# A change to a kernel

A Trainium2 kernel in raw Bass. Each change is traced through the code before it is run; then its result is given, and at the end why.

## The inputs

From the reference program:

~~~python
D_MODEL = 1024
BATCH = 1
SEQ = 256
DEPTH = 2
F32 = jnp.float32
PLE_DIM = 256
EPS = 1e-6
NEG = -1e30
TINY = 1e-30
SSD_W = D_MODEL
SSD_HEAD_DIM = 64
SSD_H = SSD_W // SSD_HEAD_DIM
SSD_G = 2
SSD_HG = SSD_H // SSD_G
SSD_N = 128
SSD_CONV = 5
SSD_XBC = SSD_W + 2 * SSD_G * SSD_N
SSD_CHUNK = 64
HG_W = D_MODEL
HG_HEAD_DIM = 128
HG_H = HG_W // HG_HEAD_DIM
HG_CHUNK = 16
ML_W = D_MODEL
ML_HEAD_DIM = 128
ML_H = ML_W // ML_HEAD_DIM
ML_CHUNK = 64
N_BRANCH = 3
D_FF = 2816
FFN_CONV = 3
IN_SIZES = (SSD_W, SSD_XBC, 2 * SSD_H,
            HG_W, 2 * HG_W, HG_W, HG_W,
            ML_W, ML_W, ML_W, 2 * ML_H, 2 * ML_H, ML_W,
            N_BRANCH * D_MODEL)
N_IN = sum(IN_SIZES)
DEPTH_2 = 1
MIX_WIDTH = D_MODEL
ATTN_WIDTH = MIX_WIDTH // 2
POOL_WIDTH = MIX_WIDTH - ATTN_WIDTH
N_DIFF_HEADS = 4
DIFF_HEAD_DIM = ATTN_WIDTH // (2 * N_DIFF_HEADS)
DIFF_VALUE_DIM = 2 * DIFF_HEAD_DIM
ROT_DIM = DIFF_HEAD_DIM // 4
ROPE_THETA = 500000.0
Q_BLOCK = 128
TOP_K_IN_GROUP = 2
def setup_inputs(seed=0):
    out = dict(first_inputs(seed))
    for name, value in second_inputs(seed + 1).items():
        if name != "x":
            out[name + "_2"] = value
    return out
def setup_inputs(seed=0):
    import zlib
    import numpy as np
    out = dict(_drawn_inputs(seed))
    spreads = {}
    factors = {'ssd_d': 6.849,
     'ssd_norm_g': 3.826,
     'hg_lb_raw': 5.278,
     'hg_norm_g': 6.539,
     'ml_i_bias': 8.0,
     'ml_norm_g': 7.413,
     'norm_ffn_g': 2.998,
     'ffn_conv_b': 3.005,
     'norm1_g_2': 8.0,
     'lambda_q1_2': 8.0,
     'lambda_k1_2': 8.0,
     'lambda_q2_2': 3.501,
     'lambda_k2_2': 8.0,
     'subln_g_2': 8.0,
     'pool_scale_2': 4.29,
     'norm2_g_2': 6.824,
     'b_router_group_2': 8.0,
     'b_router_expert_2': 8.0,
     'final_g_2': 2.957}
    for name, (base, spread) in spreads.items():
        noise = np.random.default_rng([zlib.crc32(name.encode()), seed]).standard_normal(out[name].shape)
        drawn = base * np.exp(spread * noise) if base else spread * noise
        out[name] = jnp.asarray(drawn.astype(out[name].dtype))
    for name, factor in factors.items():
        out[name] = (out[name] * factor).astype(out[name].dtype)
    return out
~~~

## The kernel

This version passes the check below. Parts that the changes do not touch are left out, as marked.

~~~python
from contextlib import ExitStack
import numpy as np
import concourse.bass as bass
from concourse import mybir
F32 = mybir.dt.float32
U32 = mybir.dt.uint32
F32R = mybir.dt.float32r
I32 = mybir.dt.int32
ONE_BITS = 0x3F800000
ALU = mybir.AluOpType
ACT = mybir.ActivationFunctionType
AX_X = mybir.AxisListType.X
P = 128
D = 1024
S = 256
KC = D // P
T = S // P
DEPTH = 2
EPS = 1e-6
NEG = -1e30
TINY = 1e-30
LN_FLOOR = 2.0 ** -60
# ... lines 23 to 29 stand in the diff
RING = 4
ERING = 6
GBANKS = 3
KINDS = (["rows"] + ["z"] * 4 + ["xbc"] * 6 + ["hf"] * 8 + ["hq"] * 4 + ["hi"] * 4 + ["hg"] * 4
# ... lines 34 to 36 left out
OF = {k: KINDS.index(k) for k in dict.fromkeys(KINDS)}
PAIRS1 = 3
ADA1 = len(KINDS)
KINDS = KINDS + ["ada"] * (2 * PAIRS1)
UNITS = len(KINDS)
def unit_order():
    out, mk, bh, o = [ADA1, ADA1 + 1], OF["mk"], OF["bh"], OF["out"]
    ple = OF["ple"]
# ... lines 45 to 53 stand in the diff
    return out
ORDER = unit_order()
POS = {n: at for at, n in enumerate(ORDER)}
# ... lines 57 to 59 left out
        kind = KINDS[n]
# ... lines 61 to 74 left out
USE, USES = bank_uses()
EARLY = [n for n, kind in enumerate(KINDS) if kind in ("z", "xbc", "hf", "hq", "hi", "hg")]
MID = [n for n, kind in enumerate(KINDS) if kind in ("gh", "gm", "bh", "bm", "out")][2:]
SPLIT = EARLY + MID + [n for n, kind in enumerate(KINDS) if kind in ("up", "down")]
SPLITS = len(SPLIT)
NTH_SPLIT = {n: i for i, n in enumerate(SPLIT)}
# ... lines 81 to 103 left out
ADA_FIRST = 6
WIN2 = ADA_FIRST
# ... lines 106 to 174 left out
    def __init__(self, sem, per_layer, credit=0):
        self.sem, self.per, self.credit = sem, per_layer, credit
    def at(self, lay, n):
        return lay * self.per + (self.credit + n)
class Steps:
    def __init__(self, eng, sem):
        self.eng, self.sem, self.n = eng, sem, 0
    def done(self, ins):
        ins.then_inc(self.sem, 1)
        self.n += 1
    def wait(self, back=0):
        self.eng.wait_ge(self.sem, self.n - back)
def program(nc, stream, par_d, con_d, x_d, par2_d, con2_d, out, upto=None):
    ctx = ExitStack()
    with ctx:
# ... lines 190 to 196 left out
        as_r, at = {}, 0
        for name, first, n in (("hidden_low", 0, 50), ("weights_and_u_split", 58, 40), ("hidden_and_weights_high", 102, 28)):
# ... lines 199 to 216 left out
        rstd = sb("rstd", [P, 2, 2, S])
        small = sb("small", [P, 256])
        rowt = sb("rowt", [EXPERTS, S])
        mod = sb("mod", [P, 80])
        eps = sb("eps", [P, 1])
# ... lines 222 to 224 left out
        def chunks(at, n):
            return arena[:, at:at + n, :]
# ... lines 227 to 231 left out
        def flat(at, n):
            return arena[:, at:at + n, :].rearrange("p c s -> p (c s)")
# ... lines 234 to 238 left out
        HE = (8, 16)
        HATT = 24
        MQ, MK, MO, MERGED = 106, 114, 66, 122
        MVT, ME, MA, HSUM, GH, GM = 32, (51, 54), (82, 85), 98, 88, 8
        HID, FT, PLE, PLG = 8, (98, 100), 42, 50
        WHI, UHI, HIDHI = (58, 66, 74), 82, 102
        WHI1, ULO1 = (106, 114, 122), 90
        WHI2, UHI2, YHHI, YMHI, MGHI = (0, 42, 74), 16, 24, 114, 24
        SQ = 106
        Q2, K2, V2, U2, V2T, O2, P2 = 0, 4, 8, 12, 16, 20, 24
        PADA, PADB, EA, WA, WAT, RD = 28, 33, (38, 42), (46, 48), (50, 52), 54
# ... lines 250 to 256 left out
        G, A = banks[:GBANKS], banks[GBANKS:]
# ... lines 258 to 267 left out
        hsum = flat(HSUM, 8).rearrange("p (i a e) -> p i a e", i=T, a=8)
# ... lines 269 to 291 left out
        def p2(name, i=0, n=1):
            at = PAR2[name]
            return flat(PAR2_AT, 3)[:, at + i:at + i + n]
        def signal(name, per_layer, credit=0):
            return Signal(sem(name), per_layer, credit)
# ... lines 297 to 299 left out
        dve_step, act_step, eps_set = sem("dve_step"), sem("act_step"), sem("eps_set")
        unit_done = signal("unit_done", UNITS)
        freed = [signal(f"bank{i}_read", USES_PER_BANK) for i in range(GBANKS)]
        center = signal("center_taps_done", 6 + 22)
        sq_ready = signal("squares_ready", 8)
# ... lines 305 to 310 stand in the diff
        sp_abs = signal("softplus_abs", 1)
# ... lines 312 to 336 left out
        yrs = signal("ssd_rstd_ready", 1)
        ys_fin = signal("ssd_branch_ready", 1)
        hsig = signal("hg_sigmoids_ready", 2)
        hsilu = signal("hg_silus_ready", 1)
        hclamp = signal("hg_forget_clamped", 2)
# ... lines 342 to 348 left out
        ho_ok = signal("hg_sums_ready", 4)
# ... lines 350 to 356 stand in the diff
        mqk = signal("ml_qk_ready", ML_H)
        marg = signal("ml_arguments_ready", ML_H)
        mexp = signal("ml_decays_ready", ML_H)
# ... lines 360 to 370 stand in the diff
        silu_ok = signal("ffn_silu_ready", 22)
        whi_ok = signal("weights_high_ready", SPLITS)
        wlo_ok = signal("weights_low_ready", SPLITS)
        uhi_ok = signal("u_high_ready", 24)
        ulo_ok = signal("u_low_ready", 6)
# ... lines 376 to 388 left out
        o2_sq, o2_ss, o2_rs, o2_fin = sem("diff_squares"), sem("diff_square_sums"), sem("diff_rstd"), sem("diff_out")
# ... lines 390 to 394 left out
        gate_ok, hide_ok, y2_fin = sem("expert_gate"), sem("expert_hidden"), sem("x_final")
# ... lines 396 to 424 left out
        def evac(lay, unit):
            k = USE[unit]
            s = freed[k % GBANKS]
            return s.sem, s.at(lay, k // GBANKS + 1)
        def last(kind):
            return OF[kind] + KINDS.count(kind) - 1
# ... lines 431 to 436 stand in the diff
        for i in range(22):
# ... lines 438 to 448 left out
            if i == 1:
                sched.append(("xs_turn", 0))
            if i == 2:
                sched.append(("cb", 0))
# ... lines 453 to 464 stand in the diff
            if 0 <= k - 1 < HSTEPS:
                sched.append(("hgB", k - 1))
            if 0 <= k - 2 < HSTEPS:
                sched.append(("hgC", k - 2))
            if 1 <= k <= 5:
# ... lines 470 to 501 stand in the diff
            if 1 <= i < 23:
                sched.append(("hid", i - 1))
# ... lines 504 to 589 left out
        def _(pe):
# ... lines 591 to 596 stand in the diff
                sub = (n - OF["down"]) % 3 if kind == "down" else 0
                if n in NTH_SPLIT:
                    pe.wait_ge(whi_ok.sem, whi_ok.at(lay, NTH_SPLIT[n] + 1))
# ... lines 600 to 656 left out
                elif n in NTH_SPLIT:
                    ks = min(KC, FC - KC * sub) if kind == "down" else KC
                    whi, wlo = (x.rearrange("p (k m) -> p k m", k=KC) for x in (high(n), ring_r[:, POS[n] % RING, :]))
                    if kind == "up":
                        xhi, xlo = chunks_r(UHI, KC), u_r
                    elif kind == "down":
                        xhi, xlo = (chunks_r(at + KC * sub, ks) for at in (HIDHI, HID))
                    elif kind in HILO:
                        xhi, xlo = (chunks_r(at, KC) for at in HILO[kind])
                    elif kind in ("gh", "gm"):
                        xhi, xlo = chunks_r(UHI2, KC), u_r
                    else:
# ... lines 669 to 682 stand in the diff
                    for c in range(2):
                        for k in range(ks):
                            mm = pe.matmul(bank[:, c * S:(c + 1) * S], wlo[:, k, c * P:(c + 1) * P], xhi[:, k, :],
# ... lines 686 to 711 left out
            def item(kind, k, lay):
# ... lines 713 to 836 left out
                elif kind == "mlB":
# ... lines 838 to 844 stand in the diff
# ... lines 845 to 848 left out
                elif kind == "mlC":
# ... lines 850 to 853 left out
                    for t, d, parts in ((0, 0, ((0, 0),)), (0, 1, ((256, 0), (512, 1))),
                                        (1, 0, ((128, 0), (384, 1))), (1, 1, ((640, 1),))):
                        for n, (at, i) in enumerate(parts):
                            mm = pe.matmul(A[3 + t][:, d * 129:(d + 1) * 129], w[:, at:at + P], mvtok[:, i, k, :],
# ... lines 858 to 865 stand in the diff
# ... lines 866 to 872 left out
            def gemm2(m, x):
# ... lines 874 to 876 left out
# ... lines 877 to 882 stand in the diff
# ... lines 883 to 906 left out
# ... lines 907 to 913 stand in the diff
                    n = m - WIN2 - 5
# ... lines 915 to 983 left out
            for m in range(WOUT2, ROUTER):
                gemm2(m, chunks(O2, KC))
# ... lines 986 to 997 stand in the diff
# ... lines 998 to 1178 left out
        def _(act):
            st = Steps(act, act_step)
            def unit(lay, n):
# ... lines 1182 to 1207 left out
                elif kind in ("xbc", "up"):
# ... lines 1209 to 1211 left out
                    for c in range(2):
# ... lines 1213 to 1216 left out
                        a = act.activation(arena[:, dst, :], bank[:, c * S:(c + 1) * S], ACT.Identity,
                                           scale=pc(wn, ch * width + width // 2), bias=pc(bn, ch))
                    a.then_inc(center.sem, 1)
                else:
                    dst = {"z": Z, "hf": HF, "hq": HQ, "hg": HG, "mq": MQ, "mk": MK, "mo": MO,
                           "gs": MERGED, "gh": GH, "gm": GM, "pleg": PLG}[kind]
                    func = {"z": ACT.Silu, "gs": ACT.Sigmoid, "gh": ACT.Sigmoid, "gm": ACT.Sigmoid,
                            "pleg": ACT.Sigmoid}.get(kind, ACT.Copy)
                    at = dst + 2 * j
# ... lines 1226 to 1235 stand in the diff
            def keep_h(lay):
                act.activation(h[:].rearrange("p c s -> p (c s)"), flat(PLG, KC), ACT.Copy)
            def ada_item(k, lay):
                n = ADA1 + 2 * k + 1
                ada_read(lay * PAIRS1 + k, USE[n] % GBANKS, (unit_done.sem, unit_done.at(lay, POS[n] + 1)), ADA_L[k])
            def item(kind, k, lay):
                if kind in ("unit", "read"):
                    unit(lay, k)
# ... lines 1244 to 1268 stand in the diff
                    if k == 2:
# ... lines 1270 to 1276 stand in the diff
                            act.wait_ge(merge_ok.sem, merge_ok.at(lay, j + 1))
                        x = u[:, 2 * j:2 * j + 2, :].rearrange("p c s -> p (c s)") if k == 1 else flat(src + 2 * j, 2)
                        act.activation(flat_r(dst + 2 * j, 2), x, ACT.Copy).then_inc(uhi_ok.sem, 1)
# ... lines 1280 to 1298 left out
                elif kind == "hsig":
# ... lines 1300 to 1302 left out
                    act.activation(halves(HF, k), halves(HF, k), ACT.Sigmoid).then_inc(hsig.sem, 1)
                elif kind == "hsilu":
                    act.activation(flat(HQ, KC), flat(HQ, KC), ACT.Silu)
                    act.activation(flat(HG, KC), flat(HG, KC), ACT.Silu).then_inc(hsilu.sem, 1)
# ... lines 1307 to 1315 stand in the diff
                    act.activation(small_f(k), small_f(k), ACT.Ln, scale=1.0 / LN_FLOOR).then_inc(hln.sem, 1)
# ... lines 1317 to 1329 left out
                        act.activation(flat(HQ + 2 * n, 2), A[4][:, :], ACT.Copy).then_inc(ho_cp.sem, 1)
# ... lines 1331 to 1353 stand in the diff
                    for m in high_before(k):
                        act.wait_ge(unit_done.sem, unit_done.at(lay, POS[m] + 1))
                    if i == len(EARLY):
                        act.wait_ge(unit_done.sem, unit_done.at(lay, POS[last("bs")] + 1))
# ... lines 1358 to 1362 left out
                        act.wait_ge(unit_done.sem, unit_done.at(lay, POS[last("bh")] + 1))
# ... lines 1364 to 1371 left out
            def norm2(n):
                x = h[:].rearrange("p c s -> p (c s)")
                for j in range(4):
# ... lines 1375 to 1385 stand in the diff
            act.activation(mod[:, 64:72], mod[:, 64:72], ACT.Silu).then_inc(cs_ok, 1)
# ... lines 1387 to 1391 left out
            def ada_read2(n):
                if n >= 2:
                    act.wait_ge(ada_mm, DEPTH * PAIRS1 + n - 1)
                ada_read(DEPTH * PAIRS1 + n, PAIR_BANK[n][0], done2(pair2(n) + 1), ADA[n % 2])
            norm2(1)
            ada_read2(0)
# ... lines 1398 to 1405 stand in the diff
            for m in range(WIN2, WIN2 + 8):
                act.wait_ge(*done2(m))
                b, before = use2(m)
                act.activation(flat(Q2 + 2 * WIN_ORDER[m - WIN2], 2), G[b][:, :], ACT.Copy).then_inc(freed[b].sem, 1)
            ada_read2(3)
            ada_read2(4)
            def exps(hd):
                act.wait_ge(sc_max, hd + 1)
                for i in range(T):
                    for c in range(2):
                        n = 4 * (hd % 2) + 2 * c + i
                        act.activation(arena[:, EA[hd % 2] + 2 * c + i, :], A[hd % 2 * 2 + c][:, i * S:(i + 1) * S], ACT.Exp,
                                       scale=HD2 ** -0.5, bias=small[:, 8 + n:9 + n],
# ... lines 1419 to 1425 left out
            for n in range(2):
                act.wait_ge(o2_ok, 2 * n + 2)
# ... lines 1428 to 1440 stand in the diff
            act.activation(small[:, 8:16], small[:, 0:8], ACT.Exp).then_inc(r_exp, 1)
            act.wait_ge(r_sh, 2)
            act.activation(small[:, 18:20], small[:, 16:18], ACT.Exp).then_inc(r_exp, 1)
# ... lines 1444 to 1497 left out
        def _(dve):
# ... lines 1499 to 1567 left out
            def clamp_tails(b):
# ... lines 1569 to 1571 left out
                ts(halves(HF, b), halves(HF, b), LN_FLOOR, None, ALU.max).then_inc(hclamp.sem, 1)
            def item(kind, k, lay):
# ... lines 1574 to 1582 stand in the diff
                            .then_inc(u_ready.sem, 1)
                    for j in range(4):
                        dve.wait_ge(uhi_ok.sem, uhi_ok.at(lay, 20 * k + j + 1))
# ... lines 1586 to 1588 left out
                    ins.then_inc(ulo_ok.sem, 1)
                elif kind == "ada_cols":
                    n, b = lay * PAIRS1 + k, USE[ADA1 + 2 * k] % GBANKS
# ... lines 1592 to 1608 stand in the diff
                    st.wait()
                    st.done(tt(small[:, 16:32], raw[0], small[:, 0:16], ALU.subtract))
# ... lines 1611 to 1708 left out
                        ins.then_inc(yz_ok.sem, 1)
# ... lines 1710 to 1715 stand in the diff
                    ins.then_inc(ys_fin.sem, 1)
                elif kind == "hclamp":
                    dve.wait_ge(hsig.sem, hsig.at(lay, 1))
# ... lines 1719 to 1769 left out
                elif kind == "hgC":
# ... lines 1771 to 1776 left out
                    for i in range(T):
                        j = 1 - i if l == 8 else i
                        o = hatt[:, i, :, j * P:(j + 1) * P]
                        src = A[k % 2 * 2 + i][:, :].rearrange("p (a s) -> p a s", a=4)
                        if l in (0, 8):
                            ins = V.tensor_copy(o, src)
                        else:
                            mask = cn("lev", (l - 1) * P, l * P).bitcast(U32).rearrange("p (a s) -> p a s", a=1)
# ... lines 1785 to 1791 stand in the diff
# ... lines 1792 to 1808 left out
                elif kind == "mlC":
# ... lines 1810 to 1826 left out
                    for i in range(T):
# ... lines 1828 to 1851 stand in the diff
                            ins = stt(arena[:, MO + c, :], A[q][:, a * S:(a + 1) * S], pc("ml_g", c), arena[:, MO + c, :],
# ... lines 1853 to 1866 left out
                elif kind == "ple_add":
# ... lines 1868 to 1872 left out
# ... lines 1873 to 1891 stand in the diff
# ... lines 1892 to 1923 left out
            W = S + 16
# ... lines 1925 to 2008 left out
# ... lines 2009 to 2015 stand in the diff
# ... lines 2016 to 2185 left out
    seg, at = {}, 0
# ... lines 2187 to 2237 left out
    ada = units(i["w_ada_2"][0])[DEPTH * 2 * PAIRS1:]
# ... lines 2239 to 2274 left out
~~~

## The check

Each version is built for the chip and then run in the instruction-level simulator with its race detector on. The run must end, and the outputs must be finite and agree with the reference within bounds. A version can fail by a data race, a semaphore race, a deadlock, NaN or inf, wrong values, a read of memory that it has not written, or a refusal by the build. The simulator fills memory that was never written with NaN and refuses most reads of bytes that still belong to an earlier tile. The race detector takes semaphore waits and drains, with what follows from them, as order. Queue order serves between TensorE's matmuls and transposes, except in the row-tile case below; on another engine it does not order a compute instruction's write after an earlier compute instruction's read, whatever the distance. It also counts as data races, when nothing orders them, two engines on one PSUM bank and 32-partition quadrant, reads included; two matmuls from different row tiles of one tiling mode into one bank and quadrant; and two Pool instructions in which different Q7 cores both read or both write the same 16 partitions, the cores being counted from each operand's start partition. A wait on an engine's compute instruction covers its earlier compute instructions. Most reads of SBUF or PSUM bytes last written under another tensor's name are refused, padding included.

## Change 1, to the kernel above

~~~diff
--- before.py
+++ after.py
@@ -23,7 +23,7 @@
 SSD_H, HG_H, ML_H = 16, 8, 8
 SSD_CONV, FFN_CONV = 5, 3
 FF = 2816
-HG_DELAY = 3
+HG_DELAY = 1
 FC = FF // P
 UC = 2 * P
 UNIT = KC * UC
@@ -45,9 +45,9 @@
     for n in range(ADA1):
         if n != ple:
             out.append(n)
-        if n == bh + 2:
+        if n == OF["gh"] + 1:
             out += [ADA1 + 2, ADA1 + 3]
-        elif n == o - 1:
+        elif n == bh + 2:
             out += [ADA1 + 4, ADA1 + 5]
         elif n == o + 3:
             out.append(ple)
@@ -305,6 +305,7 @@
         ss_ready = signal("square_sums_ready", 2)
         rs_ready = signal("rstd_ready", 2)
         u_ready = signal("u_ready", 16)
+        ur_ready = signal("u_scaled_by_rstd", 4)
         lb_in = signal("lb_shifted", 1)
         lb_exp = signal("lb_exponentials", 1)
         nega_exp = signal("a_exponential", 1)
@@ -350,7 +351,7 @@
         ho_cp = signal("hg_sums_copied", 4)
         hsq = signal("hg_squares_ready", 1)
         hss = signal("hg_square_sums_ready", 1)
-        hrs = signal("hg_rstd_ready", 1)
+        hrs = signal("hg_rstd_ready", 4)
         yh_fin = signal("hg_branch_ready", 1)
         ones_ok = signal("ml_v_ones_set", 1)
         msig = signal("ml_output_gate_ready", 1)
@@ -360,11 +361,11 @@
         matt = signal("ml_weights_ready", ML_H)
         mnum = signal("ml_sums_ready", ML_H)
         mh_cp = signal("ml_sums_read", ML_H)
-        mcen = signal("ml_centred", 1)
-        msq = signal("ml_squares_ready", 1)
-        mvar = signal("ml_variance_ready", 1)
-        mrs = signal("ml_rstd_ready", 1)
-        mhn = signal("ml_normalised", 1)
+        mcen = signal("ml_centred", 2)
+        msq = signal("ml_squares_ready", 2)
+        mvar = signal("ml_variance_ready", 2)
+        mrs = signal("ml_rstd_ready", 2)
+        mhn = signal("ml_normalised", 2)
         mhT = signal("ml_transposed", 4)
         ym_fin = signal("ml_branch_ready", 4)
         merge_ok = signal("merged_ready", 4)
@@ -431,6 +432,8 @@
         sched = [("norm", 0), ("ada", 0), ("ada_read", 0), ("split", 1), ("unit", 0), ("ada_cols", 0), ("lb", 0), ("split", 2), ("rows", 0)]
         for n in range(1, OF["hf"]):
             sched += [("split", n + 2), ("unit", n)]
+            if n == 2:
+                sched.append(("keep_h", 0))
             if n in (3, 6, 9):
                 sched.append((f"rows{n // 3}", 0))
         sched.append(("silu_x", 0))
@@ -453,12 +456,11 @@
             if 0 <= k - 2 < SSD_H:
                 sched.append(("y", k - 2))
         mq = OF["mq"]
-        sched += [("hsig", 0), ("products", mq), ("products", mq + 1), ("products", mq + 2), ("ssd_norm", 0), ("hsig", 1),
-                  ("read", mq), ("hclamp", 0), ("ssd_scale", 0), ("hsilu", 0), ("hlog", 0), ("products", mq + 3),
-                  ("read", mq + 1), ("read", mq + 2), ("read", mq + 3)]
-        for i in range(3, 24):
-            if i >= 4:
-                sched.append(("products", mq + i))
+        sched += [("hsig", 0), ("products", mq), ("products", mq + 1), ("ssd_norm", 0), ("ssd_root", 0), ("hsig", 1), ("read", mq),
+                  ("hclamp", 0), ("ssd_scale", 0), ("hsilu", 0), ("read", mq + 1), ("hlog", 0)]
+        gh = OF["gh"]
+        for i in range(2, 24):
+            sched.append(("products", mq + i))
             k = i - HG_DELAY
             if 0 <= k < HSTEPS:
                 sched.append(("hgA", k))
@@ -470,32 +472,44 @@
                 sched.append(("hclamp_late", k - 1))
             if k == 6:
                 sched.append(("hlog", 1))
-            if i >= 4:
-                sched.append(("read", mq + i))
+            if i == 16:
+                sched.append(("msig", 0))
+            sched.append(("read", mq + i))
             if k - 2 == 8:
                 sched.append(("ho", 0))
-        gh = OF["gh"]
-        sched += [("ho", 1), ("products", gh), ("hnorm", 0), ("products", gh + 1), ("msig", 0),
-                  ("read", gh), ("read", gh + 1), ("xsplit", 1), ("split", gh + 2), ("split", gh + 3)]
+            if k - 2 == 17:
+                sched.append(("ho", 1))
+            if k - 3 == 17:
+                sched.append(("hnorm", 0))
+        sched += [("products", gh), ("products", gh + 1), ("read", gh), ("read", gh + 1), ("ada", 1), ("xsplit", (1, range(4))),
+                  ("ada_read", 1), ("split", gh + 2), ("split", gh + 3)]
         bh, bm, out_, up = OF["bh"], OF["bm"], OF["out"], OF["up"]
         for i in range(10):
             if i >= 2:
                 sched += [("split", MID[i]), ("unit", gh + i)] if i < 8 else [("products", bh + i - 8)]
+            if i == 2:
+                sched.append(("ada_cols", 1))
             if i < 8:
                 sched.append(("mlA", i))
             if i == 7:
-                sched.append(("xsplit", 2))
+                sched.append(("xsplit", (2, range(4))))
             if 0 <= i - 1 < 8:
                 sched.append(("mlB", i - 1))
+            if i == 9:
+                sched.append(("mlturn", 0))
             if 0 <= i - 2 < 8:
                 sched.append(("mlC", i - 2))
-        sched += [("split", bh + 2), ("read", bh), ("mlnorm", 0), ("read", bh + 1), ("products", bh + 2), ("split", bh + 3),
-                  ("ada", 1), ("mlturn", 0), ("read", bh + 2), ("ada_read", 1), ("split", bm), ("products", bh + 3), ("ada_cols", 1),
-                  ("read", bh + 3), ("xsplit", 3), ("split", bm + 1)]
+            if i == 6:
+                sched.append(("mlcentre", 0))
+            elif i == 8:
+                sched.append(("mlscale", 0))
+        sched += [("hi", bh + 2), ("mlcentre", 1), ("lo", bh + 2), ("mlscale", 1), ("read", bh), ("products", bh + 2), ("read", bh + 1),
+                  ("xsplit", (3, range(2))), ("split", bh + 3), ("ada", 2), ("mlturn", 1), ("xsplit", (3, range(2, 4))),
+                  ("read", bh + 2), ("ada_read", 2), ("split", bm), ("products", bh + 3), ("ada_cols", 2), ("read", bh + 3), ("split", bm + 1)]
         sched += [("split", bm + 2), ("unit", bm), ("split", bm + 3), ("unit", bm + 1), ("split", out_), ("unit", bm + 2),
-                  ("split", out_ + 1), ("unit", bm + 3), ("ada", 2), ("xsplit", 4), ("ada_read", 2), ("split", out_ + 2)]
-        sched += [("unit", out_), ("ada_cols", 2), ("split", out_ + 3), ("unit", out_ + 1), ("split", up), ("unit", out_ + 2),
-                  ("unit", out_ + 3), ("split", up + 1), ("norm", 1), ("unit", OF["ple"])]
+                  ("xsplit", (4, range(3))), ("split", out_ + 1), ("unit", bm + 3), ("xsplit", (4, range(3, 4))), ("split", out_ + 2)]
+        sched += [("unit", out_), ("split", out_ + 3), ("unit", out_ + 1), ("square", 0), ("split", up), ("unit", out_ + 2),
+                  ("square", 1), ("unit", out_ + 3), ("square", 2), ("square", 3), ("norm", 1), ("split", up + 1), ("unit", OF["ple"])]
         for i in range(24):
             if i < 22:
                 sched += [("split", up + i + 2), ("unit", up + i)]
@@ -591,6 +605,7 @@
             RHS = {"bs": Z}
             NEED = {"bs": (ys_fin, 1)}
             HILO = {"bh": (YHHI, HQ), "bm": (YMHI, MO), "out": (MGHI, MERGED)}
+            LATE = {OF["bm"]: 4, OF["out"]: 6}
             FIRST = {EARLY[0]: 0, MID[0]: 1, OF["bh"]: 2, OF["bm"]: 3, OF["out"]: 4, OF["up"]: 5}
             def unit(lay, n):
                 kind = KINDS[n]
@@ -669,14 +684,28 @@
                         xhi, xlo = chunks_r(UHI, KC), chunks_r(ULO1, KC)
                     first = FIRST.get(n)
                     end = kind != "down" or sub == 2
+                    if first is not None:
+                        late = LATE.get(n, KC)
+                        for k0, k1 in ((0, late), (late, KC)):
+                            for part, ww in enumerate((whi, wlo)):
+                                if part == 1 and k0 < k1:
+                                    pe.wait_ge(wlo_ok.sem, wlo_ok.at(lay, NTH_SPLIT[n] + 1))
+                                for c in range(2):
+                                    for k in range(k0, k1):
+                                        if part == c == 0 and k % 2 == 0:
+                                            pe.wait_ge(uhi_ok.sem, uhi_ok.at(lay, 4 * first + k // 2 + 1))
+                                        pe.matmul(bank[:, c * S:(c + 1) * S], ww[:, k, c * P:(c + 1) * P], xhi[:, k, :],
+                                                  start=(c == part == k == 0), stop=False, skip_group_check=True)
+                        pe.wait_ge(ulo_ok.sem, ulo_ok.at(lay, first + 1))
+                        for c in range(2):
+                            for k in range(KC):
+                                mm = pe.matmul(bank[:, c * S:(c + 1) * S], whi[:, k, c * P:(c + 1) * P], xlo[:, k, :],
+                                               start=False, stop=(k == KC - 1), skip_group_check=True)
+                        mm.then_inc(unit_done.sem, 1)
+                        return
                     for c in range(2):
                         for part, xx in enumerate((xhi, xlo)):
                             for k in range(ks):
-                                if first is not None and c == 0:
-                                    if part == 0 and k % 2 == 0:
-                                        pe.wait_ge(uhi_ok.sem, uhi_ok.at(lay, 4 * first + k // 2 + 1))
-                                    elif part == 1 and k == 0:
-                                        pe.wait_ge(ulo_ok.sem, ulo_ok.at(lay, first + 1))
                                 pe.matmul(bank[:, c * S:(c + 1) * S], whi[:, k, c * P:(c + 1) * P], xx[:, k, :],
                                           start=(sub == 0 and c == part == k == 0), stop=False, skip_group_check=True)
                     pe.wait_ge(wlo_ok.sem, wlo_ok.at(lay, NTH_SPLIT[n] + 1))
@@ -838,7 +867,7 @@
                     if k:
                         pe.wait_ge(matt.sem, matt.at(lay, k))
                     else:
-                        pe.wait_ge(hrs.sem, hrs.at(lay, 1))
+                        pe.wait_ge(hrs.sem, hrs.at(lay, 4))
                         pe.wait_ge(ones_ok.sem, ones_ok.at(lay, 1))
                         for n in (last("mv") - 1, last("mv")):
                             pe.wait_ge(*evac(lay, n))
@@ -858,8 +887,8 @@
                                            start=(n == 0), stop=(n == len(parts) - 1))
                     mm.then_inc(mnum.sem, 1)
                 elif kind == "mlturn":
-                    pe.wait_ge(mhn.sem, mhn.at(lay, 1))
-                    for q in range(4):
+                    pe.wait_ge(mhn.sem, mhn.at(lay, k + 1))
+                    for q in (2 * k, 2 * k + 1):
                         for a in range(2):
                             for i in range(T):
                                 mm = pe.transpose(A[q][:, a * S + i * P:a * S + (i + 1) * P], hsum[:, i, 2 * q + a, :], ident)
@@ -877,6 +906,8 @@
                 w = ring[:, m % RING, :].rearrange("p (k m) -> p k m", k=KC)
                 for c in range(2):
                     for k in range(KC):
+                        if m == WIN2 and c == 0:
+                            pe.wait_ge(u_ready.sem, u_ready.at(DEPTH, KC + k + 1))
                         mm = pe.matmul(G[b][:, c * S:(c + 1) * S], w[:, k, c * P:(c + 1) * P], x[:, k, :],
                                        start=(k == 0), stop=(k == KC - 1))
                 mm.then_inc(unit_done.sem, 1)
@@ -907,7 +938,6 @@
             ada_cols2(2)
             if upto == "ada":
                 return
-            pe.wait_ge(u_ready.sem, u_ready.at(DEPTH, 2))
             for m in range(WIN2, WIN2 + 8):
                 gemm2(m, u)
                 if m in (WIN2 + 5, WIN2 + 6):
@@ -986,12 +1016,13 @@
             norm2(3)
             if upto == "attn":
                 return
-            pe.wait_ge(u_ready.sem, u_ready.at(DEPTH, 3))
             pe.wait_ge(*landed2(ROUTER))
             w = ring[:, ROUTER % RING, :].rearrange("p (k m) -> p k m", k=KC)
             for i in range(T):
                 o = A[0][:, i * 64:i * 64 + 36]
                 for k in range(KC):
+                    if i == 0:
+                        pe.wait_ge(u_ready.sem, u_ready.at(DEPTH, 2 * KC + k + 1))
                     pe.matmul(o, u[:, k, i * P:(i + 1) * P], w[:, k, 0:36], start=(k == 0), stop=False)
                 mm = pe.matmul(o, con[0:1, CON["ones"]:CON["ones"] + P], p2("b_route", 0, 36)[0:1], start=False, stop=True)
             mm.then_inc(unit_done.sem, 1)
@@ -1226,10 +1257,10 @@
                     if kind == "mo" and j == 0:
                         act.wait_ge(ys_fin.sem, ys_fin.at(lay, 1))
                     act.activation(flat(at, 2), bank[:, :], func).then_inc(f.sem, 1)
-            def rstd_of(src, log, outp, n, ready):
-                st.done(act.activation(log, src, ACT.Ln, scale=1.0 / n, bias=eps[:, 0:1]))
-                st.wait()
-                act.activation(outp, log, ACT.Exp, scale=-0.5).then_inc(ready.sem, 1)
+            def prime():
+                act.activation(small[:, 255:256], eps[:, 0:1], ACT.Sqrt)
+            def deviation(out, src, n):
+                return act.activation(out, src, ACT.Sqrt, scale=1.0 / n, bias=eps[:, 0:1])
             def ada_read(n, b, done, at):
                 act.wait_ge(*done)
                 act.activation(flat(at, 2), G[b][:, :], ACT.Copy).then_inc(ada_cp, 1)
@@ -1244,25 +1275,33 @@
                 elif kind == "ada_read":
                     ada_item(k, lay)
                 elif kind == "norm":
-                    for j in range(4):
+                    for j in range(4 if k == 0 else 0):
                         x = h[:, 2 * j:2 * j + 2, :].rearrange("p c s -> p (c s)")
-                        if k == 1:
-                            act.wait_ge(*evac(lay, OF["out"] + j))
-                        elif lay:
+                        if lay:
                             act.wait_ge(h_new.sem, h_new.at(lay - 1, j + 1))
                             x = flat(PLG + 2 * j, 2)
                         else:
                             act.wait_ge(x_in, 16)
                         act.activation(flat(SQ + 2 * j, 2), x, ACT.Square).then_inc(sq_ready.sem, 1)
+                    if k == 0:
+                        prime()
                     act.wait_ge(ss_ready.sem, ss_ready.at(lay, k + 1))
-                    rstd_of(A[4][:, 0:S], rstd[:, 0, 0, :], rstd[:, 1, 0, :], D, rs_ready)
-                    if lay and k == 0:
-                        keep_h(lay)
+                    deviation(rstd[:, 0, 0, :], A[4][:, 0:S], D).then_inc(rs_ready.sem, 1)
                     for j in range(4):
                         act.wait_ge(u_ready.sem, u_ready.at(lay, KC * k + 2 * j + 2))
                         act.activation(flat_r(UHI + 2 * j, 2), u[:, 2 * j:2 * j + 2, :].rearrange("p c s -> p (c s)"),
                                        ACT.Copy).then_inc(uhi_ok.sem, 1)
+                elif kind == "square":
+                    act.wait_ge(*evac(lay, OF["out"] + k))
+                    if k == 2:
+                        prime()
+                    act.activation(flat(SQ + 2 * k, 2), h[:, 2 * k:2 * k + 2, :].rearrange("p c s -> p (c s)"), ACT.Square)\
+                        .then_inc(sq_ready.sem, 1)
+                elif kind == "keep_h":
+                    if lay:
+                        keep_h(lay)
                 elif kind == "xsplit":
+                    k, pieces = k
                     src, dst = ((None, UHI2), (HQ, YHHI), (MO, YMHI), (MERGED, MGHI))[k - 1]
                     if k in (1, 2):
                         act.wait_ge(yh_fin.sem, yh_fin.at(lay, 1))
@@ -1270,7 +1309,7 @@
                         act.wait_ge(marg.sem, marg.at(lay, 8))
                     elif k == 4:
                         act.wait_ge(unit_done.sem, unit_done.at(lay, POS[last("bh")] + 1))
-                    for j in range(4):
+                    for j in pieces:
                         if k == 3:
                             act.wait_ge(ym_fin.sem, ym_fin.at(lay, j + 1))
                         elif k == 4:
@@ -1307,9 +1346,10 @@
                 elif kind == "ssd_norm":
                     act.wait_ge(yz_ok.sem, yz_ok.at(lay, 1))
                     act.activation(flat(XBC, KC), flat(Z, KC), ACT.Square).then_inc(ysq.sem, 1)
+                elif kind == "ssd_root":
+                    prime()
                     act.wait_ge(yss.sem, yss.at(lay, 1))
-                    rstd_of(A[0][:, :], rstd[:, 0].rearrange("p a s -> p (a s)"),
-                            rstd[:, 1].rearrange("p a s -> p (a s)"), D // 2, yrs)
+                    deviation(rstd[:, 0].rearrange("p a s -> p (a s)"), A[0][:, :], D // 2).then_inc(yrs.sem, 1)
                 elif kind == "hlog":
                     act.wait_ge(hclamp.sem, hclamp.at(lay, k + 1))
                     act.activation(halves(HF, k), halves(HF, k), ACT.Ln)
@@ -1331,23 +1371,23 @@
                 elif kind == "hnorm":
                     act.wait_ge(ho_cp.sem, ho_cp.at(lay, 4))
                     act.activation(flat(HE[0], KC), flat(HQ, KC), ACT.Square).then_inc(hsq.sem, 1)
+                    prime()
                     act.wait_ge(hss.sem, hss.at(lay, 1))
                     for q in range(4):
-                        a = act.activation(flat(HE[1] + 2 * q, 2), A[q][:, :], ACT.Ln, scale=1.0 / P, bias=eps[:, 0:1])
-                    st.done(a)
-                    st.wait()
-                    act.activation(flat(HE[1], KC), flat(HE[1], KC), ACT.Exp, scale=-0.5).then_inc(hrs.sem, 1)
+                        deviation(flat(HE[1] + 2 * q, 2), A[q][:, :], P).then_inc(hrs.sem, 1)
                 elif kind == "msig":
                     act.wait_ge(*evac(lay, last("mo")))
                     act.activation(flat(MO, KC), flat(MO, KC), ACT.Sigmoid).then_inc(msig.sem, 1)
                 elif kind == "mlA":
                     act.wait_ge(marg.sem, marg.at(lay, k + 1))
                     act.activation(flat(ME[k % 2], 3), flat(ME[k % 2], 3), ACT.Exp).then_inc(mexp.sem, 1)
-                elif kind == "mlnorm":
-                    act.wait_ge(mcen.sem, mcen.at(lay, 1))
-                    act.activation(flat(SQ, KC), flat(HSUM, KC), ACT.Square).then_inc(msq.sem, 1)
-                    act.wait_ge(mvar.sem, mvar.at(lay, 1))
-                    rstd_of(small[:, 16:32], small[:, 32:48], small[:, 48:64], P, mrs)
+                elif kind == "mlcentre":
+                    act.wait_ge(mcen.sem, mcen.at(lay, k + 1))
+                    act.activation(flat(SQ + 4 * k, 4).rearrange("p (i a e) -> p i a e", i=T, a=4),
+                                   hsum[:, :, 4 * k:4 * k + 4, :], ACT.Square).then_inc(msq.sem, 1)
+                elif kind == "mlscale":
+                    act.wait_ge(mvar.sem, mvar.at(lay, k + 1))
+                    deviation(small[:, 32 + 8 * k:40 + 8 * k], small[:, 16 + 8 * k:24 + 8 * k], P).then_inc(mrs.sem, 1)
                 elif kind in ("split", "hi"):
                     i = NTH_SPLIT[k]
                     act.wait_ge(landed[POS[k] % RING], 16 * (lay * (UNITS // RING) + POS[k] // RING + 1))
@@ -1375,11 +1415,21 @@
                     if n == 1:
                         act.wait_ge(h_new.sem, h_new.at(DEPTH - 1, j + 1))
                         x = flat(PLG, KC)
+                    elif n == 2:
+                        act.wait_ge(u_ready.sem, u_ready.at(DEPTH, 2 * j + 2))
                     elif n == 3:
                         act.wait_ge(freed[use2(WOUT2 + j)[0]].sem, use2(WOUT2 + j)[1] + 1)
+                    if j == 2:
+                        prime()
                     act.activation(flat(SQ + 2 * j, 2), x[:, j * 512:(j + 1) * 512], ACT.Square).then_inc(sq_ready.sem, 1)
                 act.wait_ge(ss_ready.sem, ss_ready.at(DEPTH, n))
-                rstd_of(A[4][:, 0:S], rstd[:, 0, 0, :], rstd[:, 1, 0, :], D, rs_ready)
+                deviation(rstd[:, 0, 0, :], A[4][:, 0:S], D).then_inc(rs_ready.sem, 1)
+            def modulate2(n):
+                for c in range(KC):
+                    act.wait_ge(ur_ready.sem, ur_ready.at(n - 2, c // 2 + 1))
+                    scale, shift = ((48, 0), (56, 24))[n - 2]
+                    act.activation(u[:, c, :], u[:, c, :], ACT.Identity, scale=mod[:, scale + c:scale + c + 1],
+                                   bias=mod[:, shift + c:shift + c + 1]).then_inc(u_ready.sem, 1)
             act.dma_start(h[:].rearrange("p c s -> p (c s)"), x_d).then_inc(x_in, 16)
             act.wait_ge(eps_set, 1)
             act.wait_ge(par2_in, 16)
@@ -1398,8 +1448,8 @@
             ada_read2(1)
             act.wait_ge(lam_mm, 1)
             act.activation(small[:, 2:4], A[3][:, 0:2], ACT.Exp).then_inc(lam_exp, 1)
-            act.wait_ge(u_ready.sem, u_ready.at(DEPTH, 1))
             norm2(2)
+            modulate2(2)
             ada_read2(2)
             if upto == "ada":
                 return
@@ -1428,13 +1478,12 @@
                 st.done(act.activation(flat(O2 + 2 * n, 2), G[n][:, :], ACT.Copy))
             st.wait()
             act.activation(flat(SQ, 4), flat(O2, 4), ACT.Square).then_inc(o2_sq, 1)
+            prime()
             act.wait_ge(o2_ss, 1)
             for n in range(2):
-                a = act.activation(flat(RD + 2 * n, 2), A[n][:, :], ACT.Ln, scale=1.0 / P, bias=eps[:, 0:1])
-            st.done(a)
-            st.wait()
-            act.activation(flat(RD, 4), flat(RD, 4), ACT.Exp, scale=-0.5).then_inc(o2_rs, 1)
+                deviation(flat(RD + 2 * n, 2), A[n][:, :], P).then_inc(o2_rs, 1)
             norm2(3)
+            modulate2(3)
             if upto == "attn":
                 return
             act.wait_ge(r_sh, 1)
@@ -1574,9 +1623,11 @@
                 if kind in ("unit", "read"):
                     unit(lay, k)
                 elif kind == "norm":
-                    dve.wait_ge(rs_ready.sem, rs_ready.at(lay, k + 1))
                     if k == 0:
                         dve.wait_ge(par_in, 16 * (lay + 1))
+                    dve.wait_ge(rs_ready.sem, rs_ready.at(lay, k + 1))
+                    st.done(V.reciprocal(rstd[:, 1, 0, :], rstd[:, 0, 0, :]))
+                    st.wait()
                     x = chunks(PLG, KC) if lay and k == 0 else h
                     for c in range(KC):
                         stt(u[:, c, :], x[:, c, :], pc(("mix_g", "ffn_g")[k], c), rstd[:, 1, 0, :], ALU.mult, ALU.mult)\
@@ -1592,17 +1643,19 @@
                     dve.wait_ge(ada_mm, n + 1)
                     V.tensor_copy(mod[:, 4 * n:4 * n + 4], G[b][:, 0:4]).then_inc(freed[b].sem, 1)
                 elif kind == "xsplit":
+                    k, pieces = k
                     at, hi = ((None, UHI2), (HQ, YHHI), (MO, YMHI), (MERGED, MGHI))[k - 1]
                     if k == 1:
                         dve.wait_ge(unit_done.sem, unit_done.at(lay, POS[OF["gh"] + 1] + 1))
-                    for j in range(4):
+                    for j in pieces:
                         dve.wait_ge(uhi_ok.sem, uhi_ok.at(lay, 4 * k + j + 1))
                         if k == 1:
                             x, low = (t[:, 2 * j:2 * j + 2, :].rearrange("p c s -> p (c s)") for t in (u, u_r))
                         else:
                             x, low = flat(at + 2 * j, 2), flat_r(at + 2 * j, 2)
                         ins = tt(low, x, flat_r(hi + 2 * j, 2).bitcast(F32), ALU.subtract)
-                    ins.then_inc(ulo_ok.sem, 1)
+                    if 3 in pieces:
+                        ins.then_inc(ulo_ok.sem, 1)
                 elif kind == "lb":
                     raw = [par[:, PAR["lb_raw"] + 16 * i:PAR["lb_raw"] + 16 * i + 16] for i in range(DEPTH)]
                     st.done(tt(small[:, 0:16], raw[0], raw[1], ALU.max))
@@ -1710,6 +1763,8 @@
                 elif kind == "ssd_scale":
                     V.memset(mvtok[:, :, :, P:P + 1], 1.0).then_inc(ones_ok.sem, 1)
                     dve.wait_ge(yrs.sem, yrs.at(lay, 1))
+                    st.done(V.reciprocal(rstd[:, 1].rearrange("p a s -> p (a s)"), rstd[:, 0].rearrange("p a s -> p (a s)")))
+                    st.wait()
                     for c in range(KC):
                         ins = stt(arena[:, Z + c, :], arena[:, Z + c, :], pc("ssd_g", c), rstd[:, 1, c // 4, :],
                                   ALU.mult, ALU.mult)
@@ -1785,7 +1840,11 @@
                             ins = V.copy_predicated(o, mask.broadcast_to([P, 4, P]), src)
                     ins.then_inc(hcp.sem, 1)
                 elif kind == "hnorm":
-                    dve.wait_ge(hrs.sem, hrs.at(lay, 1))
+                    for q in range(4):
+                        dve.wait_ge(hrs.sem, hrs.at(lay, q + 1))
+                        ins = V.reciprocal(flat(HE[1] + 2 * q, 2), flat(HE[1] + 2 * q, 2))
+                    st.done(ins)
+                    st.wait()
                     for c in range(KC):
                         ins = stt(arena[:, HQ + c, :], arena[:, HQ + c, :], pc("hg_g", c), arena[:, HE[1] + c, :],
                                   ALU.mult, ALU.mult)
@@ -1828,24 +1887,29 @@
                         ins = stt(hsum[:, i, k, :], A[3 + i][:, 129:129 + P], small[:, 13 + 2 * i:14 + 2 * i],
                                   hsum[:, i, k, :], ALU.mult, ALU.add)
                     ins.then_inc(mh_cp.sem, 1)
-                elif kind == "mlnorm":
-                    dve.wait_ge(mh_cp.sem, mh_cp.at(lay, 8))
-                    x = flat(HSUM, KC).rearrange("p (n e) -> p n e", n=16)
-                    st.done(V.tensor_reduce(small[:, 0:16], x, AX_X, ALU.add))
-                    st.wait()
-                    st.done(ts(small[:, 0:16], small[:, 0:16], 1.0 / P, None, ALU.mult))
-                    st.wait()
-                    tt(x, x, small[:, 0:16].rearrange("p (n e) -> p n e", e=1).broadcast_to([P, 16, P]), ALU.subtract)\
-                        .then_inc(mcen.sem, 1)
-                    dve.wait_ge(msq.sem, msq.at(lay, 1))
-                    V.tensor_reduce(small[:, 16:32], flat(SQ, KC).rearrange("p (n e) -> p n e", n=16), AX_X, ALU.add)\
-                        .then_inc(mvar.sem, 1)
-                    dve.wait_ge(mrs.sem, mrs.at(lay, 1))
-                    tt(x, x, small[:, 48:64].rearrange("p (n e) -> p n e", e=1).broadcast_to([P, 16, P]), ALU.mult)\
-                        .then_inc(mhn.sem, 1)
+                elif kind in ("mlcentre", "mlscale"):
+                    x = hsum[:, :, 4 * k:4 * k + 4, :]
+                    s0 = small[:, 16 + 8 * k:24 + 8 * k]
+                    v = s0.rearrange("p (i a) -> p i a", i=T)
+                    b = s0.rearrange("p (i a e) -> p i a e", i=T, e=1).broadcast_to([P, T, 4, P])
+                    if kind == "mlcentre":
+                        dve.wait_ge(mh_cp.sem, mh_cp.at(lay, 4 * k + 4))
+                        st.done(V.tensor_reduce(v, x, AX_X, ALU.add))
+                        st.wait()
+                        st.done(ts(s0, s0, 1.0 / P, None, ALU.mult))
+                        st.wait()
+                        tt(x, x, b, ALU.subtract).then_inc(mcen.sem, 1)
+                    else:
+                        dve.wait_ge(msq.sem, msq.at(lay, k + 1))
+                        V.tensor_reduce(v, flat(SQ + 4 * k, 4).rearrange("p (i a e) -> p i a e", i=T, a=4), AX_X, ALU.add)\
+                            .then_inc(mvar.sem, 1)
+                        dve.wait_ge(mrs.sem, mrs.at(lay, k + 1))
+                        st.done(V.reciprocal(s0, small[:, 32 + 8 * k:40 + 8 * k]))
+                        st.wait()
+                        tt(x, x, b, ALU.mult).then_inc(mhn.sem, 1)
                 elif kind == "mlturn":
                     dve.wait_ge(msig.sem, msig.at(lay, 1))
-                    for q in range(4):
+                    for q in (2 * k, 2 * k + 1):
                         dve.wait_ge(mhT.sem, mhT.at(lay, q + 1))
                         for a in range(2):
                             c = 2 * q + a
@@ -1873,19 +1937,20 @@
                     tt(g, g, h[:, 2 * k:2 * k + 2, :].rearrange("p c s -> p (c s)"), ALU.add).then_inc(h_new.sem, 1)
             def norm2(n, scale, shift):
                 dve.wait_ge(rs_ready.sem, rs_ready.at(DEPTH, n))
+                st.done(V.reciprocal(rstd[:, 1, 0, :], rstd[:, 0, 0, :]))
+                st.wait()
                 if shift is None:
                     for c in range(KC):
-                        ins = stt(h[:, c, :] if n == 1 else arena[:, c, :], (chunks(PLG, KC) if n == 1 else h)[:, c, :], p2(scale, c), rstd[:, 1, 0, :],
-                                  ALU.mult, ALU.mult)
-                    ins.then_inc(*((u_ready.sem, 1) if n == 1 else (y2_fin, 1)))
+                        ins = stt(h[:, c, :] if n == 1 else arena[:, c, :], (chunks(PLG, KC) if n == 1 else h)[:, c, :], p2(scale, c),
+                                  rstd[:, 1, 0, :], ALU.mult, ALU.mult)
+                        if n == 1:
+                            ins.then_inc(u_ready.sem, 1)
+                    if n != 1:
+                        ins.then_inc(y2_fin, 1)
                     return
-                st.done(tt(u[:], h[:], rstd[:, 1, 0:1, :].broadcast_to([P, KC, S]), ALU.mult))
-                st.wait()
-                for c in range(KC):
-                    ins = ts(u[:, c, :], u[:, c, :], mod[:, scale + c:scale + c + 1], mod[:, shift + c:shift + c + 1],
-                             ALU.mult, ALU.add)
-                ins.then_inc(u_ready.sem, 1)
-            V.memset(eps[:], EPS).then_inc(eps_set, 1)
+                for j in range(4):
+                    tt(u[:, 2 * j:2 * j + 2, :], h[:, 2 * j:2 * j + 2, :], rstd[:, 1, 0:1, :].broadcast_to([P, 2, S]), ALU.mult)\
+                        .then_inc(ur_ready.sem, 1)
             dve.wait_ge(con_in, 16)
             for lay in range(n_layers):
                 for kind, k in sched:
@@ -2009,7 +2074,11 @@
             for n in (3, 4, 5):
                 dve.wait_ge(freed[PAIR_BANK[n][0]].sem, PAIR_BANK[n][1] + 1)
             st.done(stt(mod[:, 56:64], mod[:, 32:40], 1.0, p2("n2_g", 0, 8), ALU.add, ALU.mult))
-            dve.wait_ge(o2_rs, 1)
+            for n in range(2):
+                dve.wait_ge(o2_rs, n + 1)
+                ins = V.reciprocal(flat(RD + 2 * n, 2), flat(RD + 2 * n, 2))
+            st.done(ins)
+            st.wait()
             for hd in range(HEADS2):
                 ins = stt(arena[:, O2 + hd, :], arena[:, O2 + hd, :], mod[:, 73:74], arena[:, RD + hd, :], ALU.mult, ALU.mult)
             ins.then_inc(o2_fin, 1)
~~~

### Trace

1. The diff in order.
- HG_DELAY 3→1. Two ada pairs move in `unit_order`.
- New semaphore `u_scaled_by_rstd` (4). `hrs` goes to 4, and `mcen`, `msq`, `mvar`, `mrs`, `mhn` go to 2.
- Schedule: new items keep_h, ssd_root, square, mlcentre, mlscale. xsplit now carries a pair, and mlturn is in halves.
- PE: LATE table, a new first-unit loop over hi/lo parts, `hrs` at 4, mlturn by half, per-chunk waits on `u_ready`.
- ACT: `rstd_of` is replaced by `prime` (Sqrt into small[:,255]) and `deviation` (Sqrt with bias eps). Squares are split out, `modulate2` is added, and one `u_ready` wait is removed.
- DVE: reciprocals are added, and mlnorm is split over small[16:32] and small[32:48]. norm2 increments `u_ready` per chunk or `ur_ready` per pair. One line, `V.memset(eps[:], EPS).then_inc(eps_set, 1)`, is removed.
- DVE tail: `o2_rs` is awaited by count, with reciprocals on RD.

2. Phase two counts of `u_ready`. `signal("u_ready", 16)` with `at(DEPTH, n)` gives 32 + n. In norm2(1) DVE increments on each of 8 chunks, reaching 40. `modulate2(2)` on ACT increments 8 times, reaching 48. `modulate2(3)` increments 8 more, reaching 56. PE waits at `at(DEPTH, KC + k + 1)` = 41..48 for WIN2, and at `2 * KC + k + 1`, 49..56, for the router. ACT norm2(2) waits `2 * j + 2` = 34, 36, 38, 40 for the final h pairs. First, middle and last trips agree. A wait of 41 cannot be met by DVE alone, since DVE stops at 40 and modulate2(2) follows ACT's norm2(2), which waits for 40.

3. `ur_ready`: `at(n - 2, c // 2 + 1)` gives 1,1,2,2,3,3,4,4 for n=2 and 5..8 for n=3. DVE's loop over j gives four increments per call. The counts match. ACT modulates u chunk c in place after the DVE pair that wrote it, so that access is ordered.

4. mlcentre and mlscale. DVE waits `mh_cp` at 4k+4: 4, then 8. k=0 reduces hsum heads 0..3 into small[16:24], centres, and increments `mcen` to 1. ACT squares into SQ chunks 0..3 of its range and increments `msq`. DVE reduces into small[16:24] again and increments `mvar`. ACT `deviation` writes small[32:40], and DVE reciprocates back into small[16:24] behind `mrs`. The second half uses small[24:32] and small[40:48]. Each of the five signals rises by 2 per layer, which equals the new per-layer size. The pattern on hsum[:, :, 4k:4k+4, :] has three free dims on each operand.
The SQ bytes, 106..113, also carry MQ. The schedule places mlcentre 0 at i=6 after mlC item 4, while mlA 7 is issued only at i=7. Whether mlA reads MQ there or an earlier product does is in lines left out, so this stays open.

5. The `hrs` change. ACT increments once per q, 4 per layer, and DVE waits 1..4 with a reciprocal after each. PE's mlB at k=0 waits `hrs.at(lay, 4)`, which covers all reads of A[0..3]. This closes.

6. First-unit loop on PE. For k0,k1 = (0, KC) and (KC, KC), the second pass is empty and `part == 1 and k0 < k1` keeps its wait out. For OF["bm"] late is 4: k 0..3 hi, then lo, then k 4..7. Start is set only at c==part==k==0, so the bits of the bank are cleared once. Matmuls at c=1 find clear bits and overwrite, then accumulate, as the Trainium skill's PSUM page states. The xsplit pieces for bm are range(2), then range(2, 4). k=4 waits for `uhi_ok` at 4·3+3 = 15 of its layer, which is the third piece.

7. xsplit order. Lower-half increments of `ulo_ok` fire only `if 3 in pieces`, once per xsplit index. With norm 0 and norm 1 that is 6 in total per layer, matching `signal("u_low_ready", 6)`.

8. The new `prime` and `deviation` read `eps[:, 0:1]`. Who writes eps? In the earlier code the writer is `V.memset(eps[:], EPS).then_inc(eps_set, 1)`, standing between DVE's norm2 definition and `dve.wait_ge(con_in, 16)`. The diff shows it with a minus. Was it moved? The added lines were searched for `eps_set` and for a memset of eps: the only added memset-like neighbours are none, and no plus line names `eps_set`. The hunk header `-1873,19 +1937,20` counts out exactly: 9 context lines with 10 removed, and 9 context with 11 added. The next hunk begins at 2009/2074, an offset of 65, which is what 64 + 1 gives. So no hidden insertion lies between.

9. Is there still a waiter? ACT's opening reads:
`act.dma_start(h..., x_d).then_inc(x_in, 16)`
`act.wait_ge(eps_set, 1)`
`act.wait_ge(par2_in, 16)`
These are context lines in the diff, so they remain. `eps_set` is created as a plain `sem("eps_set")` with no starting credit. Could some other increment sit in a left-out line? The passing code waits only for 1, and the deleted line supplies that one itself. A second increment elsewhere, if not ordered after that one, could let the wait pass before the eps write it exists to cover. No printed line holds one.

10. Follow it to the stop. ACT issues its DMA, then waits for eps_set ≥ 1 with value 0. It never reaches the Silu on mod[64:72], so `cs_ok` stays 0. Nor does it reach the first `("norm", 0)` item, so `sq_ready` stays 0. PE cannot sum the squares and `ss_ready` stays 0. DVE passes `con_in` and its parameter wait, then blocks at `rs_ready.at(0, 1)` = 1, which only ACT's `deviation` increments. The split items need ACT's `whi_ok`, so PE's units stop as well. Nothing can advance.

11. Other places briefly. Were ACT's wait absent, eps would be read without ever having been written, but the wait stands in front of every such read. `xsplit` carries a pair, unpacked on both engines by `k, pieces = k`. The legality of Sqrt from PSUM with a pointer bias, and of reciprocal SBUF to SBUF, raises nothing. Faults such as the MQ/SQ overlap of step 4 lie far behind the first ACT wait.

12. Weighing. The lost increment of `eps_set` is certain on every schedule and comes at ACT's second instruction, ahead of any later access. The forecast is a deadlock: ACT waits for ever on `eps_set`, with PE and DVE waiting on ACT. What remains uncertain is only an unseen second writer of eps.

Verdict before the run: it deadlocks (chance of passing: 4 in 100).

### Result

The version deadlocked.

~~~text
DeadlockException: Deadlock detected!
simulate(): machine quiescent with 49 timeline(s) still parked — deadlock:
  core 0 I-12208: parked on SemWait { wait: SyncWait { sync_type: semaphore, id: 116, ant_name: Some("eps_set"), wait_mode: sem_ge_imm, wait_value: Some(1), wait_reg: None }, receive_overhead_ns: 4 }
  core 0 I-14101: parked on SemWait { wait: SyncWait { sync_type: semaphore, id: 124, ant_name: Some("rstd_ready"), wait_mode: sem_ge_imm, wait_value: Some(1), wait_reg: None }, receive_overhead_ns: 7 }
  core 0 I-17887: parked on SemWait { wait: SyncWait { sync_type: semaphore, id: 117, ant_name: Some("unit_done"), wait_mode: sem_ge_reg, wait_value: None, wait_reg: Some("SP_tmp_64") }, receive_overhead_ns: 0 }
[cut]
~~~

## Trying a fix

Steps 8 to 10 found this: the first line, `eps_set` wanting 1, is ACT's opening wait, whose only printed increment the diff deleted; the second, `rstd_ready` wanting 1, is DVE's `rs_ready` wait behind ACT. The rest is cut. The memset must return before DVE's first wait.

~~~diff
--- before.py
+++ after.py
@@ -1952,4 +1952,5 @@
                     tt(u[:, 2 * j:2 * j + 2, :], h[:, 2 * j:2 * j + 2, :], rstd[:, 1, 0:1, :].broadcast_to([P, 2, S]), ALU.mult)\
                         .then_inc(ur_ready.sem, 1)
+            V.memset(eps[:], EPS).then_inc(eps_set, 1)
             dve.wait_ge(con_in, 16)
             for lay in range(n_layers):
~~~

DVE again writes `eps` and raises `eps_set` to 1 before any wait, so ACT passes its opening wait and every bias read of `eps` is ordered after the write. The line adds no semaphore and no memory. What remains is a fault that the early stop hid, such as in the new halves over `SQ` and `MQ` or in the left-out matmul code; the printed counts agree, so a pass is expected. Chance of passing: 92 in 100.

The patched version passed the check.

The run confirms that the restored memset and increment end the deadlock and that the rest of the change passes with them. The patch cures the fault and gives up no overlap and no other part of the change. It restores the position that the line had before, ahead of `dve.wait_ge(con_in, 16)`. The try's "must return before DVE's first wait" is stricter than the rule: the increment has to come before the first DVE wait that depends on ACT, the one on `rs_ready`, and the failed run had already passed the `con_in` wait with `eps_set` at 0. The message also has a third printed line that the try passed over, a wait on `unit_done` with an SP register, which fits step 10: the units stop behind ACT. The risk over `SQ` and `MQ` that the forecast named did not show in this run; the patched version was not run on a chip.

## Why change 1 failed

The rule comes from the code and the message: a wait for at least a count that no instruction raises never passes. Before the change one DVE line served ACT's wait and also made the only printed write of `eps`, so the signal and the data came together. A chip would hang too, since the Trainium skill's page on debugging hangs names unsatisfiable semaphore waits as a cause (not run).

The trace in hindsight. The forecast was right, by the real cause. Step 8 decided it by finding the deleted memset, and steps 9 and 10 followed it to the stop. The hunk counts of step 8 recount correctly: 9 context, 10 removed, 11 added, offsets 64 and 65. The doubt of step 9 about another increment is settled: `eps_set` stayed below 1. Step 4 left the MQ/SQ overlap open on left-out lines. The patched version has the same overlap, and its run reported no race over it.

To carry over. Read every removed line of a change, also one that stands at the outer indentation beside a rewritten helper, and check whether it comes back among the added lines. For a removed line that ends in `then_inc`, search for every wait on that semaphore and every read of what the line wrote.
